# A change to a kernel

A Trainium2 kernel in Tile for eight cores. Each change is traced through the code before it is run; then its result is given, and at the end why.

## The inputs

From the reference program:

~~~python
D_MODEL = 1024
BATCH = 1
SEQ = 512
DEPTH = 1
DEC_BATCH = 1
DEC_SEQ = 1024
PAST_LEN = 128
GRID_W = 64
NA_HEADS = 8
NA_HEAD_DIM = D_MODEL // 16
NA_WIDTH = NA_HEADS * NA_HEAD_DIM
NA_KH_MAX = 8
NA_KW = 16
GLA_HEADS = 4
GLA_KEY_WIDTH = D_MODEL // 4
GLA_VAL_WIDTH = D_MODEL // 2
GLA_DK = GLA_KEY_WIDTH // GLA_HEADS
GLA_DV = GLA_VAL_WIDTH // GLA_HEADS
GLA_GATE_RANK = 16
GLA_GATE_NORMALIZER = 16.0
GLA_CHUNK = 16
D_FF = 4 * D_MODEL
RMS_EPS = 1e-6
IN_WIDTHS = (NA_WIDTH, NA_WIDTH, NA_WIDTH, GLA_KEY_WIDTH, GLA_KEY_WIDTH, GLA_VAL_WIDTH, GLA_VAL_WIDTH, GLA_GATE_RANK, GLA_GATE_RANK, D_MODEL, D_MODEL)
D_IN = sum(IN_WIDTHS)
kernel_name = 'hybrid_na_gla_encoder'
_first_inputs = setup_float32
_narrow_inputs = setup_float32
~~~

The reference program's inputs, by name, type and shape, before any split over the cores:

~~~text
x_prompt: bfloat16 [1, 512, 1024]
x_sample: bfloat16 [1, 1024, 1024]
norm_mix_g: bfloat16 [1, 1024]
w_in: bfloat16 [1, 1024, 5152]
b_in: bfloat16 [1, 5152]
na_rpb: bfloat16 [1, 8, 15, 31]
gk_fwd_w: bfloat16 [1, 16, 256]
gk_fwd_b: bfloat16 [1, 256]
gk_bwd_w: bfloat16 [1, 16, 256]
gk_bwd_b: bfloat16 [1, 256]
gla_norm_g: bfloat16 [1, 128]
w_br_na: bfloat16 [1, 512, 1024]
w_br_gla: bfloat16 [1, 512, 1024]
w_out: bfloat16 [1, 1024, 1024]
norm_mlp_g: bfloat16 [1, 1024]
w_up: bfloat16 [1, 1024, 4096]
w_down: bfloat16 [1, 4096, 1024]
norm_final_g: bfloat16 [1024]
~~~

## The kernel

This version passes the check below. Parts that the changes do not touch are left out, as marked.

~~~python
import concourse.bass as bass
import concourse.tile as tile
from concourse import mybir
from concourse.masks import make_identity
BF = mybir.dt.bfloat16
F32 = mybir.dt.float32
ACT = mybir.ActivationFunctionType
OP = mybir.AluOpType
AX = mybir.AxisListType
EPS = 1e-6
NEG = -1.0e30
ALL = ("core_a", "core_b", "hbm")
def input_shard_spec():
    return {
        "x_prompt": (None, ALL, None),
        "x_sample": (None, ALL, None),
        "na_rpb": (None, ALL, None, None),
        "gk_fwd_w": (None, None, ("core_a", "core_b")),
        "gk_bwd_w": (None, None, ("core_a", "core_b")),
        "gk_fwd_b": (None, ("core_a", "core_b")),
        "gk_bwd_b": (None, ("core_a", "core_b")),
    }
def kernel(tc, ins, outs):
    nc = tc.nc
    PE, DV, SC, GP, SY = nc.tensor, nc.vector, nc.scalar, nc.gpsimd, nc.sync
    groups = [list(range(8))]
    cst = tc.tile_pool(name="cst", bufs=1)
    wp = tc.tile_pool(name="wp", bufs=4)
    sb_cm = tc.tile_pool(name="sb", bufs=1)
    rot_cm = tc.tile_pool(name="rot", bufs=2)
    psp = tc.tile_pool(name="psp", bufs=1, space=bass.MemoryType.PSUM)
    dr = tc.tile_pool(name="dr", bufs=1, space=bass.MemoryType.DRAM)
    with cst as cst, wp as wp, psp as psp, dr as dr:
        sb = sb_cm.__enter__()
        rot = rot_cm.__enter__()
        def mmps():
            return psp.tile([128, 512], F32, name="mm", bufs=3)
        def tpps():
# ... lines 39 to 146 stand in the diff
            bias_rows(1, r, 1, (r - 4) * 32, 3, 0)
# ... lines 148 to 153 stand in the diff
            SC.activation(out=junk[:n], in_=x[:], func=ACT.Square, accum_out=ss[:n])
            ms = rot.tile([128, 1], F32, name="ms")
            DV.tensor_scalar(out=ms[:n], in0=ss[:n], scalar1=1.0 / 1024, scalar2=EPS, op0=OP.mult, op1=OP.add)
            rs = rot.tile([128, 1], F32, name="rs")
            GP.tensor_tensor(out=rs[:n], in0=ms[:n], in1=mhalf[:n], op=OP.pow)
            un = rot.tile([128, 1024], BF, name="ee", bufs=3)
            DV.tensor_scalar(out=un[:n], in0=x[:], scalar1=rs[:n], scalar2=None, op0=OP.mult)
            return un
# ... lines 162 to 174 stand in the diff
            for hf in range(2):
                ps = tpps()
                pv = ps[:].rearrange("p (k t) -> p k t", k=4)
                for k in range(4):
                    kk = hf * 4 + k
                    PE.transpose(pv[:, k, 64:192], ts[:, kk * 128:(kk + 1) * 128], idn[:])
                    PE.transpose(pv[:, k, 0:64], tp_[:64, kk * 128:(kk + 1) * 128], idn[:64, :64])
                evac(hf, pv)
        def ev_u(hf, pv):
            for k in range(4):
                kk = hf * 4 + k
                if k % 2 == 0:
                    DV.tensor_scalar(out=uT[:, kk, :], in0=pv[:, k, 0:192], scalar1=col[:, kk:kk + 1], scalar2=None, op0=OP.mult)
                else:
                    SC.activation(out=uT[:, kk, :], in_=pv[:, k, 0:192], func=ACT.Copy, scale=col[:, kk:kk + 1])
        def ev_x(hf, pv):
            SC.copy(out=xT[:, hf * 4:hf * 4 + 4, :], in_=pv[:, :, 0:192])
        tok_to_feat(uns, unp, ev_u)
        def proj(ps, lhs):
            for k in range(8):
                PE.matmul(ps, lhsT=lhs(k), rhs=uT[:, k, :], start=k == 0, stop=k == 7)
# ... lines 196 to 204 stand in the diff
        def half_evac(eng, out, pz, a, bcol, scale):
            ap = pz[a * 64:a * 64 + 64, 0:192]
            bc_ = col[a * 64:a * 64 + 64, bcol:bcol + 1]
            if len(out.shape) == 3:
                ap = ap.unsqueeze(1).to_broadcast([64, out.shape[1], 192])
            if eng is SC and scale == 1.0:
                SC.activation(out=out, in_=ap, func=ACT.Identity, bias=bc_)
            else:
                DV.tensor_scalar(out=out, in0=ap, scalar1=bc_, scalar2=scale, op0=OP.add, op1=OP.mult)
        for j in range(4):
            pz = mmps()
            proj(pz[:, 0:192], lambda k: uz[:, 0, k, j * 128:(j + 1) * 128])
            for a in range(2):
                g = 2 * (j % 2) + a
                pr = slice(0, 64) if j < 2 else slice(64, 128)
                half_evac(DV if j < 2 else SC, sA[pr, 2 * g:2 * g + 2, 0, :], pz, a, 20 + j, 0.125 if j < 2 else 1.0)
        for i in range(2):
            for j in range(4):
                pz = mmps()
# ... lines 224 to 234 stand in the diff
                proj(pz[:, 0:192], lambda k: uq[:, i, k, j * 128:(j + 1) * 128])
                for a in range(2):
# ... lines 237 to 244 stand in the diff
            proj(pz[:, 0:192], lambda k: uz[:, 1, k, g * 128:(g + 1) * 128])
            gg = rot.tile([128, 192], F32, name="gg")
            DV.tensor_scalar(out=gg[:], in0=pz[:, 0:192], scalar1=col[:, 28 + g:29 + g], scalar2=None, op0=OP.add)
# ... lines 248 to 254 stand in the diff
                    pz = mmps()
                    proj(pz[:, 0:192], lambda k: ug[i][:, j, k, f * 128:(f + 1) * 128])
# ... lines 257 to 397 stand in the diff
            for j in range(4):
                n = g * 4 + j
# ... lines 400 to 438 stand in the diff
            pv = ps[:].rearrange("p (n t) -> p n t", t=128)
# ... lines 440 to 447 stand in the diff
                ng = 2 if rk == 0 else 3
                nkey = ng * 128
                ks = slice(W0[w], W0[w] + 32)
                if rk == 0:
                    kvw, g0 = nkp[:, :, ks], 0
                else:
                    k0 = (rk - 1) * 4
# ... lines 455 to 461 stand in the diff
                sm = rot.tile([128, 1], F32, name="sm")
                SC.activation(out=P[:, 0:nkey], in_=sp[:, 0:nkey], func=ACT.Exp, bias=mx[:], accum_out=sm[:])
                rc = rot.tile([128, 1], F32, name="rc")
                DV.reciprocal(out=rc[:], in_=sm[:])
                DV.tensor_scalar(out=P[:, 0:nkey], in0=P[:, 0:nkey], scalar1=rc[:], scalar2=None, op0=OP.mult)
                pt = tpps()
                for j in range(ng):
                    PE.transpose(pt[:, j * 128:(j + 1) * 128], P[:, j * 128:(j + 1) * 128], idn[:])
                PT = rot.tile([128, 384], BF, name="PT")
                DV.tensor_copy(out=PT[:, 0:nkey], in_=pt[:, 0:nkey])
                po = atps()
                for j in range(ng):
                    PE.matmul(po[0:64, 0:128], lhsT=vn[:, w, g0 + j, :], rhs=PT[:, j * 128:(j + 1) * 128], start=j == 0, stop=j == ng - 1)
                if rk == 0:
                    SC.copy(out=sB[0:64, :, 16 * w:16 * w + 16], in_=po[0:64, 0:128].rearrange("p (r c) -> p r c", c=16))
                else:
                    s0 = (rk - 1) * 4
                    for par in range(2):
                        a = 64 + par * 64 + 16 * w
                        SC.copy(out=sB[0:64, s0:s0 + 4, a:a + 16],
                                in_=po[0:64, 0:128].rearrange("p (s two c) -> p s two c", two=2, c=16)[:, :, par, :])
        RB = sb.tile([128, 8, 192], BF, name="RB")
        with tc.collective(replica_groups=groups, shared_outs=[RB[:]], sems=1) as cc:
            (r0,) = cc.sems
            n1 = cc.remote_dma_broadcast_einops(RB[:], sB[:], remote_sem=r0, rearrange="R p S f -> S p R f")
            cc.wait_inc(r0, n1, acquire=[RB[:]])
        nao = cst.tile([128, 4, 192], BF, name="nao")
        glo = cst.tile([128, 4, 192], BF, name="glo")
        RBv = RB[:].rearrange("p (j two) t -> p j two t", two=2)
        for hf in range(2):
            DV.tensor_copy(out=glo[hf * 64:hf * 64 + 64], in_=RBv[64:128, :, hf, :])
            DV.tensor_copy(out=nao[hf * 64:hf * 64 + 64], in_=RBv[0:64, :, hf, :])
        rot_cm.__exit__(None, None, None)
        sb_cm.__exit__(None, None, None)
        sb_cm = tc.tile_pool(name="sb2", bufs=1, reuse_waits="tile")
        rot_cm = tc.tile_pool(name="rot2", bufs=2, reuse_waits="tile")
        sb = sb_cm.__enter__()
        rot = rot_cm.__enter__()
        cnt = [0]
        def wnext():
            cnt[0] += 1
            if cnt[0] <= 4:
                return sb.tile([128, 2, 8, 512], BF, name=f"w2_{cnt[0]}")
            return wunit()
        uup = []
# ... lines 507 to 520 stand in the diff
        rg = sb.tile([128, 4, 192], F32, name="rg")
        gln = sb.tile([128, 4, 192], BF, name="gln")
        for hf in range(2):
            ps = atps()
            PE.matmul(ps[:, 0:384], lhsT=ones[:], rhs=sqg[:, 2 * hf:2 * hf + 2, :], start=True, stop=True)
            rv = rg[:, 2 * hf:2 * hf + 2, :]
            SC.activation(out=rv, in_=ps[:, 0:384].rearrange("p (a t) -> p a t", a=2), func=ACT.Ln, scale=1.0 / 128, bias=epsc[:])
            SC.activation(out=rv, in_=rv, func=ACT.Exp, scale=-0.5)
        DV.scalar_tensor_tensor(out=gln[:], in0=glo[:], scalar=gn05[:], in1=rg[:], op0=OP.mult, op1=OP.mult)
        DV.tensor_tensor(out=gln[:], in0=gln[:], in1=sil[:], op=OP.mult)
        mg = sb.tile([128, 8, 192], BF, name="mg")
        ubv = [ubr[:, i].rearrange("p k c -> p (k c)").rearrange("p (k c) -> p k c", k=4) for i in range(2)]
        for f_ in range(8):
            ps = mmps()
            for i, src in enumerate((nao, gln)):
                for k in range(4):
                    PE.matmul(ps[:, i * 192:(i + 1) * 192], lhsT=ubv[i][:, k, f_ * 128:(f_ + 1) * 128], rhs=src[:, k, :], start=k == 0, stop=k == 3)
            mt = rot.tile([128, 2, 192], BF, name="mt")
            DV.scalar_tensor_tensor(out=mt[:], in0=tg[:, f_], scalar=1.0, in1=ps[:, 0:384].rearrange("p (a t) -> p a t", a=2), op0=OP.add, op1=OP.mult)
            DV.tensor_tensor(out=mg[:, f_, :], in0=mt[:, 0, :], in1=mt[:, 1, :], op=OP.add)
        h1 = sb.tile([128, 8, 192], F32, name="h1")
        psn = atps()
        for f_ in range(8):
            ps = mmps()
            for k in range(8):
                PE.matmul(ps[:, 0:192], lhsT=uo[:, f_ // 4, k, (f_ % 4) * 128:(f_ % 4 + 1) * 128], rhs=mg[:, k, :], start=k == 0, stop=k == 7)
            DV.scalar_tensor_tensor(out=h1[:, f_, :], in0=ps[:, 0:192], scalar=0.5, in1=xT[:, f_, :], op0=OP.mult, op1=OP.add)
            sq = rot.tile([128, 192], BF, name="sq")
            SC.activation(out=sq[:], in_=h1[:, f_, :], func=ACT.Square)
            PE.matmul(psn[:, 0:192], lhsT=ones[:], rhs=sq[:], start=f_ == 0, stop=f_ == 7)
        rn = sb.tile([128, 192], F32, name="rn")
        SC.activation(out=rn[:], in_=psn[:, 0:192], func=ACT.Ln, scale=1.0 / 1024, bias=epsc[:])
        SC.activation(out=rn[:], in_=rn[:], func=ACT.Exp, scale=-0.5)
        u2 = sb.tile([128, 8, 192], BF, name="u2")
        for f_ in range(8):
            DV.scalar_tensor_tensor(out=u2[:, f_, :], in0=h1[:, f_, :], scalar=col[:, 48 + f_:49 + f_], in1=rn[:], op0=OP.mult, op1=OP.mult)
        hd = sb.tile([128, 32, 192], BF, name="hd")
        for f_ in range(32):
            ps = mmps()
            u = uup[f_ // 8]
            for k in range(8):
                PE.matmul(ps[:, 0:192], lhsT=u[:, (f_ // 4) % 2, k, (f_ % 4) * 128:(f_ % 4 + 1) * 128], rhs=u2[:, k, :], start=k == 0, stop=k == 7)
            rl_ = rot.tile([128, 192], BF, name="rl_")
            SC.activation(out=rl_[:], in_=ps[:, 0:192], func=ACT.Relu)
            DV.tensor_tensor(out=hd[:, f_, :], in0=rl_[:], in1=rl_[:], op=OP.mult)
        pts, ptp = tpps(), tpps()
        pss, psq = atps(), atps()
        udv = [[u[:, j].rearrange("p k c -> p (k c)").rearrange("p (k c) -> p k c", k=4) for j in range(2)] for u in udn]
        for f_ in range(8):
            ps = mmps()
            for k in range(32):
                PE.matmul(ps[:, 0:192], lhsT=udv[k // 8][(k // 4) % 2][:, k % 4, f_ * 128:(f_ + 1) * 128], rhs=hd[:, k, :], start=k == 0, stop=k == 31)
            h2 = rot.tile([128, 192], F32, name="h2")
            DV.tensor_tensor(out=h2[:], in0=ps[:, 0:192], in1=h1[:, f_, :], op=OP.add)
            sq = rot.tile([128, 192], BF, name="sq")
            SC.activation(out=sq[:], in_=h2[:], func=ACT.Square)
            hg = rot.tile([128, 192], BF, name="hg")
            DV.tensor_scalar(out=hg[:], in0=h2[:], scalar1=col[:, 56 + f_:57 + f_], scalar2=None, op0=OP.mult)
            PE.matmul(pss[:, 0:1], lhsT=sq[:, 64:192], rhs=ones[:, 0:1], start=f_ == 0, stop=f_ == 7)
            PE.matmul(psq[0:64, 0:1], lhsT=sq[:, 0:64], rhs=ones[:, 0:1], start=f_ == 0, stop=f_ == 7)
            PE.transpose(pts[:, f_ * 128:(f_ + 1) * 128], hg[:, 64:192], idn[:])
            PE.transpose(ptp[0:64, f_ * 128:(f_ + 1) * 128], hg[:, 0:64], idn[:])
# ... lines 583 to 593 left out
        with tc.collective(replica_groups=groups, shared_outs=[Es[:], Ep[:]], sems=2) as cc:
            ra, rb = cc.sems
            n1 = cc.remote_dma_broadcast_einops(Es[:], Os[:], remote_sem=ra, repeat="R p f -> S p R f")
            n2 = cc.remote_dma_broadcast_einops(Ep[:], Op[:], remote_sem=rb, repeat="R p f -> S p R f")
            cc.wait_inc(ra, n1, acquire=[Es[:]])
            cc.wait_inc(rb, n2, acquire=[Ep[:]])
        for r in range(8):
            SY.dma_start(out=outs[1][0, r * 128:(r + 1) * 128, :], in_=Es[:, r, :])
        SY.dma_start(out=outs[0][0].rearrange("(r t) d -> t r d", t=64), in_=Ep[:])
        rot_cm.__exit__(None, None, None)
        sb_cm.__exit__(None, None, None)
~~~

## The check

Each version is built for the chip and then run in the instruction-level simulator with its race detector on. The run must end, and the outputs must be finite and agree with the reference within bounds. A version can fail by a data race, a semaphore race, a deadlock, NaN or inf, wrong values, a read of memory that it has not written, or a refusal by the build. The simulator fills memory that was never written with NaN and refuses most reads of bytes that still belong to an earlier tile. Tile gives a tile its slot at its first write; tiles of one tag take their slots in the order in which the code first writes them, while other ready work may be reordered; a deadlock over slots is found when the kernel is built.

## Change 1, to the kernel above

~~~diff
--- before.py
+++ after.py
@@ -39,108 +39,96 @@
             return psp.tile([128, 1024], BF, name="tp", bufs=2)
         def atps():
             return psp.tile([128, 512], F32, name="at", bufs=3)
+        idn = cst.tile([128, 128], BF, name="idn")
+        make_identity(nc, idn[:])
+        V = cst.tile([128, 128], BF, name="V")
+        GP.memset(V[64:96, :], 0.0)
         xs = cst.tile([128, 1024], BF, name="xs")
         xp = cst.tile([64, 1024], BF, name="xp")
         SY.dma_start(out=xs[:], in_=ins["x_sample"][0])
         SY.dma_start(out=xp[:], in_=ins["x_prompt"][0])
-        V = cst.tile([128, 128], BF, name="V")
-        GP.memset(V[:], 0.0)
         b = ins["b_in"]
-        def brow(r0, n, c0, src):
-            GP.dma_start(out=V[r0:r0 + n, c0:c0 + src.shape[1]], in_=src)
-        def b2(c0, n, w):
-            return b[0:1, c0:c0 + n * w].rearrange("o (n w) -> (o n) w", w=w)
+        gw = cst.tile([32, 128], BF, name="gw")
+        GP.memset(gw[:], 0.0)
+        def rows(t):
+            return t.rearrange("o (n w) -> (o n) w", w=128)
+        SC.dma_start(out=V[0:8, :], in_=rows(ins["norm_mix_g"][0:1, :]))
+        SC.dma_start(out=V[8:32, :], in_=rows(b[0:1, 0:3072]))
+        GP.dma_start(out=V[65:66, 0:32], in_=b[0:1, 3072:3104])
+        SY.dma_start(out=V[32:48, :], in_=rows(b[0:1, 3104:5152]))
+        SC.dma_start(out=V[48:56, :], in_=rows(ins["norm_mlp_g"][0:1, :]))
+        SY.dma_start(out=V[56:64, :], in_=ins["norm_final_g"].rearrange("(n w) -> n w", w=128))
+        GP.dma_start(out=V[64:65, :], in_=ins["gla_norm_g"][0:1, :])
+        GP.dma_start(out=V[66:67, 0:64], in_=ins["gk_fwd_b"][0:1, :])
+        GP.dma_start(out=V[66:67, 64:128], in_=ins["gk_bwd_b"][0:1, :])
+        GP.dma_start(out=gw[0:16, 0:64], in_=ins["gk_fwd_w"][0])
+        GP.dma_start(out=gw[16:32, 64:128], in_=ins["gk_bwd_w"][0])
+        hist = []
+        def wdma(out, in_):
+            d = SY.dma_start(out=out, in_=in_)
+            if len(hist) >= 3:
+                tc.add_manual_dep(d.ins, hist[-3].ins.name, mybir.DependencyInfo(mybir.DependencyClass.Sync, mybir.DependencyReason.DATA), reason="pace")
+            hist.append(d)
+        w_in = ins["w_in"][0]
+        def load8(u, src, c0):
+            for h_ in range(2):
+                wdma(u[:, 4 * h_:4 * h_ + 4, :], src[512 * h_:512 * h_ + 512, c0:c0 + 512].rearrange("(k p) c -> p k c", p=128))
+        def as4(u):
+            return u.rearrange("p k c -> p (k c)").rearrange("p (k c) -> p k c", k=4)
+        def load4(u, src):
+            for h_ in range(2):
+                wdma(as4(u)[:, 2 * h_:2 * h_ + 2, :], src[256 * h_:256 * h_ + 256, :].rearrange("(k p) c -> p k c", p=128))
         def wunit():
             return wp.tile([128, 2, 8, 512], BF, name="w")
-        w_in = ins["w_in"][0]
-        def wcols(src, c0):
-            return src[:, c0:c0 + 512].rearrange("(k p) c -> p k c", p=128)
         uz, uw, uq = wunit(), wunit(), wunit()
         ulr = cst.tile([128, 8, 32], BF, name="ulr")
-        SY.dma_start(out=uz[:, 0], in_=wcols(w_in, 1536))
-        SY.dma_start(out=ulr[:], in_=w_in[:, 3072:3104].rearrange("(k p) c -> p k c", p=128))
-        SY.dma_start(out=uw[:, 0], in_=wcols(w_in, 1024))
-        SY.dma_start(out=uw[:, 1], in_=wcols(w_in, 2048))
-        SY.dma_start(out=uq[:, 0], in_=wcols(w_in, 0))
-        SY.dma_start(out=uq[:, 1], in_=wcols(w_in, 512))
-        SY.dma_start(out=uz[:, 1], in_=wcols(w_in, 2560))
+        load8(uz[:, 0], w_in, 1536)
+        wdma(ulr[:], w_in[:, 3072:3104].rearrange("(k p) c -> p k c", p=128))
+        load8(uw[:, 1], w_in, 2048)
+        load8(uw[:, 0], w_in, 1024)
+        load8(uq[:, 0], w_in, 0)
+        load8(uq[:, 1], w_in, 512)
+        load8(uz[:, 1], w_in, 2560)
         ug = []
         for i in range(2):
             u = wunit()
-            SY.dma_start(out=u[:, 0], in_=wcols(w_in, 3104 + 512 * i))
-            SY.dma_start(out=u[:, 1], in_=wcols(w_in, 4128 + 512 * i))
+            load8(u[:, 0], w_in, 3104 + 512 * i)
+            load8(u[:, 1], w_in, 4128 + 512 * i)
             ug.append(u)
         ubr = wunit()
         for i, n in enumerate(("w_br_na", "w_br_gla")):
-            SY.dma_start(out=ubr[:, i].rearrange("p k c -> p (k c)").rearrange("p (k c) -> p k c", k=4),
-                         in_=ins[n][0].rearrange("(k p) c -> p k c", p=128))
+            load4(ubr[:, i], ins[n][0])
         uo = wunit()
         for i in range(2):
-            SY.dma_start(out=uo[:, i], in_=wcols(ins["w_out"][0], 512 * i))
-        brow(0, 8, 0, ins["norm_mix_g"][0:1, :].rearrange("o (n w) -> (o n) w", w=128))
-        brow(8, 24, 0, b2(0, 24, 128))
-        brow(32, 16, 0, b2(3104, 16, 128))
-        brow(48, 8, 0, ins["norm_mlp_g"][0:1, :].rearrange("o (n w) -> (o n) w", w=128))
-        brow(56, 8, 0, ins["norm_final_g"].rearrange("(n w) -> n w", w=128))
-        brow(64, 1, 0, ins["gla_norm_g"][0:1, :])
-        brow(65, 1, 0, b[0:1, 3072:3104])
-        brow(66, 1, 0, ins["gk_fwd_b"][0:1, :])
-        brow(66, 1, 64, ins["gk_bwd_b"][0:1, :])
-        gw = cst.tile([32, 128], BF, name="gw")
-        GP.memset(gw[:], 0.0)
-        GP.dma_start(out=gw[0:16, 0:64], in_=ins["gk_fwd_w"][0])
-        GP.dma_start(out=gw[16:32, 64:128], in_=ins["gk_bwd_w"][0])
-        idn = cst.tile([128, 128], BF, name="idn")
-        make_identity(nc, idn[:])
+            load8(uo[:, i], ins["w_out"][0], 512 * i)
         ones = cst.tile([128, 128], BF, name="ones")
         GP.memset(ones[:], 1.0)
         mhalf = cst.tile([128, 1], F32, name="mhalf")
         GP.memset(mhalf[:], -0.5)
         epsc = cst.tile([128, 1], F32, name="epsc")
         GP.memset(epsc[:], EPS)
-        sg16 = cst.tile([128, 1], F32, name="sg16")
-        GP.memset(sg16[0:64, :], 1.0 / 16)
-        GP.memset(sg16[64:128, :], -1.0 / 16)
-        mexc = cst.tile([128, 1], F32, name="mexc")
-        GP.memset(mexc[0:64, :], 0.0)
-        GP.memset(mexc[64:128, :], -1.0)
-        qsc = cst.tile([128, 1], F32, name="qsc")
-        GP.memset(qsc[0:64, :], 0.125)
-        GP.memset(qsc[64:128, :], 1.0)
-        onesT = sb.tile([128, 1024], BF, name="onesT", tag="st")
-        GP.memset(onesT[:], 1.0)
-        trif = cst.tile([128, 128], BF, name="trif")
-        trib = cst.tile([128, 128], BF, name="trib")
-        GP.affine_select(out=trif[:], in_=ones[:], pattern=[[1, 128]], compare_op=OP.is_ge, fill=0.0, base=0, channel_multiplier=-1)
-        GP.affine_select(out=trib[:], in_=ones[:], pattern=[[-1, 128]], compare_op=OP.is_ge, fill=0.0, base=0, channel_multiplier=1)
-        T1 = dr.tile([16, 3 * 15 * 32], BF, name="T1")
-        ngt = rot.tile([16, 1440], BF, name="ee", bufs=3)
+        rl = 1440
+        T1 = dr.tile([16, rl], BF, name="T1")
+        ngt = rot.tile([16, rl], BF, name="ee", bufs=3)
         GP.memset(ngt[:], NEG)
         GP.dma_start(out=T1[:], in_=ngt[:])
-        rl = 1440
         t1 = T1[:]
-        rp = ins["na_rpb"]
-        rps = rp[0, 0]
+        rps = ins["na_rpb"][0, 0]
         def d_ap(c0, n, bk, off, cstep):
             return bass.AP(t1.tensor, t1.offset + c0 * rl + bk * 480 + off, [[rl + cstep, n], [32, 15], [1, 16]])
         def s_ap(idx, n, cstep):
             return bass.AP(rps.tensor, rps.offset + idx, [[cstep, n], [31, 15], [1, 16]])
-        for c in range(8):
-            GP.dma_start(out=d_ap(c, 1, 0, 0, 0), in_=s_ap(15 - c, 1, 0))
+        GP.dma_start(out=d_ap(0, 8, 0, 0, 0), in_=s_ap(15, 8, -1))
         GP.dma_start(out=d_ap(8, 8, 0, 0, 1), in_=s_ap(7, 8, 0))
         GP.dma_start(out=d_ap(0, 16, 1, 0, 1), in_=s_ap(7, 16, 0))
         GP.dma_start(out=d_ap(0, 8, 2, 8, 1), in_=s_ap(7, 8, 0))
-        for c in range(8, 16):
-            GP.dma_start(out=d_ap(c, 1, 2, 16, 0), in_=s_ap(15 - c, 1, 0))
+        GP.dma_start(out=d_ap(8, 8, 2, 16, 0), in_=s_ap(7, 8, -1))
         bia = [cst.tile([128, 3, 256 if i == 0 else 384], BF, name=f"bia{i}") for i in range(3)]
         GP.memset(bia[1][:], NEG)
         GP.memset(bia[2][:], NEG)
-        def bsrc(dr0, n, rstep):
-            return bass.AP(t1.tensor, t1.offset + dr0 * 32, [[rstep * 32, n], [rl, 16], [480, 3], [1, 256]])
         def bias_rows(rk, p0, n, off, dr0, rstep):
-            for r in range(n):
-                GP.dma_start(out=bia[rk][(p0 + r) * 16:(p0 + r + 1) * 16, :, off:off + 256],
-                             in_=bass.AP(t1.tensor, t1.offset + (dr0 + rstep * r) * 32, [[rl, 16], [480, 3], [1, 256]]))
+            GP.dma_start(out=bia[rk][p0 * 16:(p0 + n) * 16, :, off:off + 256],
+                         in_=bass.AP(t1.tensor, t1.offset + dr0 * 32, [[rstep * 32, n], [rl, 16], [480, 3], [1, 256]]))
         bias_rows(0, 0, 8, 0, 7, -1)
         bias_rows(1, 0, 5, 0, 7, -1)
         for r in range(5, 8):
@@ -148,6 +136,23 @@
         for r in range(8, 13):
             bias_rows(2, r - 8, 1, (r - 8) * 32, 3, 0)
         bias_rows(2, 5, 3, 128, 2, -1)
+        rmask = cst.tile([128, 12, 128], BF, name="rmask")
+        GP.memset(rmask[:], 1.0)
+        GP.memset(rmask[:, :, 0:1], 0.0)
+        trif = cst.tile([128, 128], BF, name="trif")
+        trib = cst.tile([128, 128], BF, name="trib")
+        GP.affine_select(out=trif[:], in_=ones[:], pattern=[[1, 128]], compare_op=OP.is_ge, fill=0.0, base=0, channel_multiplier=-1)
+        GP.affine_select(out=trib[:], in_=ones[:], pattern=[[-1, 128]], compare_op=OP.is_ge, fill=0.0, base=0, channel_multiplier=1)
+        P1z = sb.tile([128, 12, 128], BF, name="P1z")
+        P2z = sb.tile([128, 12, 128], BF, name="P2z")
+        D1z = sb.tile([128, 12, 2, 128], BF, name="D1z")
+        D2z = sb.tile([128, 12, 2, 128], BF, name="D2z")
+        St = sb.tile([128, 12, 64], F32, name="St")
+        GP.memset(P1z[:, :, 0:64], 0.0)
+        GP.memset(P2z[:, :, 64:128], 0.0)
+        for t in (D1z, D2z):
+            GP.memset(t[:, :, 0, 64:128], 0.0)
+            GP.memset(t[:, :, 1, 0:64], 0.0)
         def norm_tok(x, n):
             junk = rot.tile([128, 1024], BF, name="ee", bufs=3)
             ss = rot.tile([128, 1], F32, name="ss")
@@ -162,13 +167,15 @@
         uns = norm_tok(xs, 128)
         unp = norm_tok(xp, 64)
         vps = tpps()
-        PE.transpose(vps[:, 0:128], V[:], idn[:])
-        col = cst.tile([128, 128], F32, name="col")
-        DV.tensor_copy(out=col[:], in_=vps[:, 0:128])
+        PE.transpose(vps[:, 0:96], V[0:96, :], idn[0:96, 0:96])
+        col = cst.tile([128, 96], F32, name="col")
+        DV.tensor_copy(out=col[:], in_=vps[:, 0:96])
         hb = cst.tile([128, 16], F32, name="hb")
         DV.tensor_scalar(out=hb[:], in0=col[:, 32:48], scalar1=0.5, scalar2=None, op0=OP.mult)
         gn05 = cst.tile([128, 1], F32, name="gn05")
         DV.tensor_scalar(out=gn05[:], in0=col[:, 64:65], scalar1=0.5, scalar2=None, op0=OP.mult)
+        ngkb = cst.tile([128, 1], F32, name="ngkb")
+        DV.tensor_scalar(out=ngkb[:], in0=col[:, 66:67], scalar1=-1.0, scalar2=None, op0=OP.mult)
         uT = cst.tile([128, 8, 192], BF, name="uT")
         xT = cst.tile([128, 8, 192], BF, name="xT")
         def tok_to_feat(ts, tp_, evac):
@@ -196,9 +203,9 @@
         sA = sb.tile([128, 8, 2, 192], BF, name="sA", tag="a6")
         sQ = sb.tile([128, 8, 192], BF, name="sQ", tag="sq")
         sL = sb.tile([32, 192], BF, name="sL")
-        RA = sb.tile([128, 8, 2, 192], BF, name="RA", tag="ra")
-        RQ = sb.tile([128, 8, 192], BF, name="RQ")
-        RL = sb.tile([32, 8, 192], BF, name="RL", tag="rl")
+        RA = sb.tile([128, 2, 1536], BF, name="RA")
+        RQ = sb.tile([128, 1536], BF, name="RQ")
+        RL = sb.tile([32, 1536], BF, name="RL", tag="rl")
         pz = mmps()
         proj(pz[0:32, 0:192], lambda k: ulr[:, k, :])
         DV.tensor_scalar(out=sL[:], in0=pz[0:32, 0:192], scalar1=col[0:32, 65:66], scalar2=None, op0=OP.add)
@@ -224,11 +231,15 @@
                 proj(pz[:, 0:192], lambda k: uw[:, i, k, j * 128:(j + 1) * 128])
                 for a in range(2):
                     half_evac((DV, SC)[a], sA[i * 64:i * 64 + 64, 2 * j + a, 1, :], pz, a, (16, 24)[i] + j, 1.0)
+        SEGS = ((0, 64, 0, 512), (64, 192, 512, 1536))
         with tc.collective(replica_groups=groups, shared_outs=[RL[:], RA[:]], sems=1) as cc:
             (r0,) = cc.sems
-            n1 = cc.remote_dma_broadcast_einops(RL[:], sL[:], remote_sem=r0, repeat="R p f -> S p R f")
-            n2 = cc.remote_dma_broadcast_einops(RA[:].rearrange("p r a f -> p r (a f)"), sA[:].rearrange("p r a f -> p r (a f)"), remote_sem=r0, rearrange="R p S f -> S p R f")
-            cc.wait_inc(r0, n1 + n2, acquire=[RL[:], RA[:]])
+            n_ = 0
+            for a0, a1, b0, b1 in SEGS:
+                n_ += cc.remote_dma_broadcast_einops(RL[:, b0:b1].rearrange("p (r t) -> p r t", r=8), sL[:, a0:a1], remote_sem=r0, repeat="R p t -> S p R t")
+            for a0, a1, b0, b1 in SEGS:
+                n_ += cc.remote_dma_broadcast_einops(RA[:, :, b0:b1].rearrange("p a (r t) -> p a r t", r=8), sA[:, :, :, a0:a1], remote_sem=r0, rearrange="R p S a t -> S p a R t")
+            cc.wait_inc(r0, n_, acquire=[RL[:], RA[:]])
         for i in range(2):
             for j in range(4):
                 pz = mmps()
@@ -237,8 +248,10 @@
                     half_evac((DV, SC)[i], sQ[i * 64:i * 64 + 64, 2 * j + a, :], pz, a, 8 + 4 * i + j, (0.125, 1.0)[i])
         with tc.collective(replica_groups=groups, shared_outs=[RQ[:]], sems=1) as cc:
             (r0,) = cc.sems
-            n1 = cc.remote_dma_broadcast_einops(RQ[:], sQ[:], remote_sem=r0, rearrange="R p S f -> S p R f")
-            cc.wait_inc(r0, n1, acquire=[RQ[:]])
+            n_ = 0
+            for a0, a1, b0, b1 in SEGS:
+                n_ += cc.remote_dma_broadcast_einops(RQ[:, b0:b1].rearrange("p (r t) -> p r t", r=8), sQ[:, :, a0:a1], remote_sem=r0, rearrange="R p S t -> S p R t")
+            cc.wait_inc(r0, n_, acquire=[RQ[:]])
         sil = cst.tile([128, 4, 192], BF, name="sil")
         for g in range(4):
             pz = mmps()
@@ -248,7 +261,7 @@
             tt = rot.tile([128, 192], F32, name="tt")
             SC.activation(out=tt[:], in_=gg[:], func=ACT.Tanh, scale=0.5)
             DV.scalar_tensor_tensor(out=sil[:, g, :], in0=tt[:], scalar=1.0, in1=gg[:], op0=OP.add, op1=OP.mult)
-        tg = cst.tile([128, 8, 2, 192], F32, name="tg")
+        tg = cst.tile([128, 8, 2, 192], BF, name="tg")
         for i in range(2):
             for j in range(2):
                 for f in range(4):
@@ -257,141 +270,94 @@
                     ff = i * 4 + f
                     SC.activation(out=tg[:, ff, j, :], in_=pz[:, 0:192], func=ACT.Tanh, scale=0.5, bias=hb[:, j * 8 + ff:j * 8 + ff + 1])
         tok_to_feat(xs, xp, ev_x)
-        def seq_copy(eng, dst, src):
-            eng.tensor_copy(out=dst[:, 0:512].rearrange("p (r t) -> p r t", r=8), in_=src[:, :, 0:64])
-            eng.tensor_copy(out=dst[:, 512:1536].rearrange("p (r t) -> p r t", r=8), in_=src[:, :, 64:192])
-        qd = sb.tile([128, 1536], BF, name="qd")
-        kd = sb.tile([128, 1536], BF, name="kd")
-        vv = sb.tile([128, 1536], BF, name="vv")
-        nqB = sb.tile([64, 12, 128], BF, name="nqB")
-        vW = sb.tile([128, 4, 24 * 32], BF, name="vW", tag="a6")
-        nk = sb.tile([64, 1536], BF, name="nk")
-        seq_copy(DV, qd[0:64], RA[0:64, :, 0, :])
-        seq_copy(DV, qd[64:128], RA[0:64, :, 0, :])
-        seq_copy(DV, kd[0:64], RA[64:128, :, 0, :])
-        seq_copy(DV, kd[64:128], RA[64:128, :, 0, :])
-        seq_copy(DV, vv[:], RA[:, :, 1, :])
-        zl = rot.tile([128, 1536], F32, name="fd", bufs=4)
-        zm = rot.tile([128, 1536], F32, name="fd", bufs=4)
-        for j, (src, n) in enumerate(((RL[:, :, 0:64], 512), (RL[:, 0:4, 64:192], 512), (RL[:, 4:8, 64:192], 512))):
+        QK1, vv = RA[:, 0], RA[:, 1]
+        QK2 = sb.tile([128, 1536], BF, name="QK2")
+        def ftile():
+            return rot.tile([128, 1536], F32, name="fd", bufs=4)
+        def etile():
+            return rot.tile([128, 1536], BF, name="ee", bufs=3)
+        def v12(t):
+            return t[:].rearrange("p (n t) -> p n t", t=128)
+        def v24(t):
+            return t[:].rearrange("p (n t) -> p n t", t=64)
+        def bc(t, n):
+            return t[:].unsqueeze(2).to_broadcast([128, t.shape[1], n])
+        sp_ = ftile()
+        for j in range(3):
             pz = atps()
-            PE.matmul(pz[:, :], lhsT=gw[:], rhs=src, start=True, stop=True)
             sl = slice(j * 512, (j + 1) * 512)
-            SC.activation(out=zl[:, sl], in_=pz[:], func=ACT.Abs, bias=col[:, 66:67])
-            DV.tensor_scalar(out=zm[:, sl], in0=pz[:], scalar1=col[:, 66:67], scalar2=0.0, op0=OP.add, op1=OP.min)
-        SC.activation(out=zl[:], in_=zl[:], func=ACT.Exp, scale=-1.0)
-        SC.activation(out=zl[:], in_=zl[:], func=ACT.Ln, bias=1.0)
-        DV.tensor_tensor(out=zm[:], in0=zm[:], in1=zl[:], op=OP.subtract)
-        scn = rot.tile([128, 1536], F32, name="fd", bufs=4)
-        DV.tensor_tensor_scan(out=scn[:, 0:512], data0=onesT[:, 0:512], data1=zm[:, 0:512], initial=0.0, op0=OP.mult, op1=OP.add)
-        DV.tensor_tensor_scan(out=scn[:, 512:1536], data0=onesT[:, 0:1024], data1=zm[:, 512:1536], initial=0.0, op0=OP.mult, op1=OP.add)
-        cc_ = rot.tile([128, 1536], F32, name="fd", bufs=4)
-        DV.scalar_tensor_tensor(out=cc_[:], in0=zm[:], scalar=mexc[:], in1=scn[:], op0=OP.mult, op1=OP.add)
-        DV.tensor_scalar(out=cc_[:], in0=cc_[:], scalar1=sg16[:], scalar2=None, op0=OP.mult)
-        bR = sb.tile([128, 12], F32, name="bR")
-        bL = sb.tile([128, 12], F32, name="bL")
+            PE.matmul(pz[:, :], lhsT=gw[:], rhs=RL[:, sl], start=True, stop=True)
+            SC.activation(out=sp_[:, sl], in_=pz[:], func=ACT.Softplus, scale=-1.0, bias=ngkb[:])
+        X = ftile()
+        DV.tensor_tensor_scan(out=X[:], data0=rmask[:].rearrange("p n t -> p (n t)"), data1=sp_[:], initial=0.0, op0=OP.mult, op1=OP.add)
+        bT = sb.tile([128, 12], F32, name="bT")
         bM = sb.tile([128, 12], F32, name="bM")
         bD = sb.tile([128, 24], F32, name="bD")
-        s12 = scn[:].rearrange("p (n t) -> p n t", t=128)
-        s24 = scn[:].rearrange("p (n t) -> p n t", t=64)
-        DV.tensor_scalar(out=bR[:], in0=s12[:, :, 127], scalar1=sg16[:], scalar2=None, op0=OP.mult)
-        DV.tensor_scalar(out=bM[:], in0=s12[:, :, 63], scalar1=sg16[:], scalar2=None, op0=OP.mult)
-        DV.tensor_scalar(out=bD[:], in0=s24[:, :, 31], scalar1=sg16[:], scalar2=None, op0=OP.mult)
-        DV.memset(bL[:], 0.0)
-        DV.tensor_copy(out=bL[:, 1:4], in_=bR[:, 0:3])
-        DV.tensor_copy(out=bL[:, 5:12], in_=bR[:, 4:11])
-        bQ = sb.tile([128, 12], F32, name="bQ")
-        bK = sb.tile([128, 12], F32, name="bK")
-        DV.tensor_copy(out=bQ[0:64], in_=bL[0:64])
-        DV.tensor_copy(out=bQ[64:128], in_=bR[64:128])
-        DV.tensor_copy(out=bK[0:64], in_=bR[0:64])
-        DV.tensor_copy(out=bK[64:128], in_=bL[64:128])
         dc = sb.tile([128, 12], F32, name="dc")
-        DV.tensor_tensor(out=dc[:], in0=bR[:], in1=bL[:], op=OP.subtract)
-        SC.activation(out=dc[:], in_=dc[:], func=ACT.Abs)
-        SC.activation(out=dc[:], in_=dc[:], func=ACT.Exp, scale=-1.0)
-        c12 = cc_[:].rearrange("p (n t) -> p n t", t=128)
-        c24 = cc_[:].rearrange("p (n t) -> p n t", t=64)
-        def bc(t, n):
-            return t[:].unsqueeze(2).to_broadcast([128, t.shape[1], n])
-        def ftile(nm):
-            return rot.tile([128, 1536], F32, name="fd", bufs=4)
-        def etile(nm):
-            return rot.tile([128, 1536], BF, name="ee", bufs=3)
-        qI = sb.tile([128, 1536], BF, name="qI", tag="rl")
-        kE = sb.tile([128, 1536], BF, name="kE")
-        q1 = sb.tile([128, 12, 128], BF, name="q1")
-        k1z = sb.tile([128, 12, 128], BF, name="k1z")
-        qD = sb.tile([128, 1536], BF, name="qD")
-        kDz = sb.tile([128, 12, 2, 128], BF, name="kDz", tag="ra")
-        GP.memset(k1z[:], 0.0)
-        GP.memset(kDz[:], 0.0)
-        v12 = lambda t: t[:].rearrange("p (n t) -> p n t", t=128)
-        f = ftile("k")
-        DV.tensor_tensor(out=v12(f), in0=bc(bK, 128), in1=c12, op=OP.subtract)
-        e = etile("k")
-        SC.activation(out=e[:], in_=f[:], func=ACT.Exp)
-        DV.tensor_tensor(out=kE[:], in0=kd[:], in1=e[:], op=OP.mult)
-        f = ftile("D")
-        DV.tensor_tensor(out=f[:].rearrange("p (n t) -> p n t", t=64), in0=c24, in1=bc(bD, 64), op=OP.subtract)
-        DV.tensor_scalar(out=f[:], in0=f[:], scalar1=40.0, scalar2=-40.0, op0=OP.min, op1=OP.max)
-        e = etile("D")
-        SC.activation(out=e[:], in_=f[:], func=ACT.Exp)
-        DV.tensor_tensor(out=qD[:], in0=qd[:], in1=e[:], op=OP.mult)
-        e = etile("D2")
-        SC.activation(out=e[:], in_=f[:], func=ACT.Exp, scale=-1.0)
-        for hf in range(2):
-            sl = slice(hf * 64, hf * 64 + 64)
-            DV.tensor_tensor(out=kDz[:, :, hf, sl], in0=v12(kd)[:, :, sl], in1=v12(e)[:, :, sl], op=OP.mult)
-        f = ftile("1")
-        DV.tensor_tensor(out=v12(f), in0=c12, in1=bc(bM, 128), op=OP.subtract)
-        SC.activation(out=f[:], in_=f[:], func=ACT.Abs)
-        e = etile("1")
-        SC.activation(out=e[:], in_=f[:], func=ACT.Exp, scale=-1.0)
-        DV.tensor_tensor(out=q1[0:64, :, 64:128], in0=v12(qd)[0:64, :, 64:128], in1=v12(e)[0:64, :, 64:128], op=OP.mult)
-        DV.tensor_tensor(out=q1[64:128, :, 0:64], in0=v12(qd)[64:128, :, 0:64], in1=v12(e)[64:128, :, 0:64], op=OP.mult)
-        DV.tensor_tensor(out=k1z[0:64, :, 0:64], in0=v12(kd)[0:64, :, 0:64], in1=v12(e)[0:64, :, 0:64], op=OP.mult)
-        DV.tensor_tensor(out=k1z[64:128, :, 64:128], in0=v12(kd)[64:128, :, 64:128], in1=v12(e)[64:128, :, 64:128], op=OP.mult)
-        f = ftile("q")
-        DV.tensor_tensor(out=v12(f), in0=c12, in1=bc(bQ, 128), op=OP.subtract)
-        e = etile("q")
-        SC.activation(out=e[:], in_=f[:], func=ACT.Exp)
-        DV.tensor_tensor(out=qI[:], in0=qd[:], in1=e[:], op=OP.mult)
+        GP.tensor_copy(out=bT[:], in_=v12(X)[:, :, 127])
+        GP.tensor_copy(out=bM[:], in_=v12(X)[:, :, 63])
+        DV.tensor_copy(out=bD[:, 0:24], in_=v24(X)[:, :, 31])
+        for n in range(12):
+            pass
+        DV.tensor_tensor(out=X[64:128, :], in0=X[64:128, :], in1=sp_[64:128, :], op=OP.subtract)
+        btr = bT[64:128, :]
+        GP.tensor_copy(out=dc[0:64, :], in_=bT[0:64, :])
+        for lo, L in ((0, 4), (4, 8)):
+            for i in range(L):
+                GP.tensor_copy(out=dc[64:128, lo + i:lo + i + 1], in_=bT[64:128, lo + L - 1 - i:lo + L - i])
+        SC.activation(out=dc[:], in_=dc[:], func=ACT.Exp, scale=-1.0 / 16)
+        GP.tensor_copy(out=QK2[0:64, :], in_=QK1[64:128, :])
+        GP.tensor_copy(out=QK2[64:128, :], in_=QK1[0:64, :])
+        P1 = sb.tile([128, 1536], BF, name="P1", tag="rl")
+        P2 = sb.tile([128, 1536], BF, name="P2")
+        e = etile()
+        SC.activation(out=e[:], in_=X[:], func=ACT.Exp, scale=-1.0 / 16)
+        DV.tensor_tensor(out=P1[:], in0=QK1, in1=e[:], op=OP.mult)
+        f = ftile()
+        DV.tensor_tensor(out=v12(f), in0=v12(X), in1=bc(bT, 128), op=OP.subtract)
+        e = etile()
+        SC.activation(out=e[:], in_=f[:], func=ACT.Exp, scale=1.0 / 16)
+        DV.tensor_tensor(out=P2[:], in0=QK2[:], in1=e[:], op=OP.mult)
+        q1v = QK1.rearrange("p (n t) -> p n t", t=128)
+        f = ftile()
+        DV.tensor_tensor(out=v24(f), in0=v24(X), in1=bc(bD, 64), op=OP.subtract)
+        DV.tensor_scalar(out=f[:], in0=f[:], scalar1=640.0, scalar2=-640.0, op0=OP.min, op1=OP.max)
+        for sgn, dst, src in ((-1.0, D1z, q1v), (1.0, D2z, v12(QK2))):
+            e = etile()
+            SC.activation(out=e[:], in_=f[:], func=ACT.Exp, scale=sgn / 16)
+            for hf in range(2):
+                sl = slice(hf * 64, hf * 64 + 64)
+                DV.tensor_tensor(out=dst[:, :, hf, sl], in0=src[:, :, sl], in1=v12(e)[:, :, sl], op=OP.mult)
+        f = ftile()
+        DV.tensor_tensor(out=v12(f)[:, :, 0:64], in0=v12(X)[:, :, 0:64], in1=bc(bM, 64), op=OP.subtract)
+        DV.tensor_tensor(out=v12(f)[:, :, 64:128], in0=bc(bM, 64), in1=v12(X)[:, :, 64:128], op=OP.subtract)
+        e = etile()
+        SC.activation(out=e[:], in_=f[:], func=ACT.Exp, scale=1.0 / 16)
+        DV.tensor_tensor(out=P1z[:, :, 64:128], in0=q1v[:, :, 64:128], in1=v12(e)[:, :, 64:128], op=OP.mult)
+        DV.tensor_tensor(out=P2z[:, :, 0:64], in0=v12(QK2)[:, :, 0:64], in1=v12(e)[:, :, 0:64], op=OP.mult)
         vT = sb.tile([128, 12, 64], BF, name="vT")
         kT = sb.tile([128, 12, 128], BF, name="kT")
-        for h0 in (0, 8):
-            n = min(8, 12 - h0)
-            ps = tpps()
-            pv = ps[:].rearrange("p (n t) -> p n t", t=128)
-            for j in range(n):
-                PE.transpose(pv[:, j, :], vv[:, (h0 + j) * 128:(h0 + j + 1) * 128], idn[:])
-            SC.copy(out=vT[:, h0:h0 + n, :], in_=pv[:, 0:n, 64:128])
-        for h0 in (0, 8):
-            n = min(8, 12 - h0)
-            ps = tpps()
-            pv = ps[:].rearrange("p (n t) -> p n t", t=128)
-            for j in range(n):
-                PE.transpose(pv[:, j, :], kE[:, (h0 + j) * 128:(h0 + j + 1) * 128], idn[:])
-            SC.copy(out=kT[:, h0:h0 + n, :], in_=pv[:, 0:n, :])
-        kv = []
-        for h0 in (0, 8):
-            n = min(8, 12 - h0)
+        for src, dst, c0 in ((vv, vT[:], 64), (P1[:], kT[:, :, 64:128], 64), (P2[:], kT[:, :, 0:64], 0)):
+            for h0 in (0, 8):
+                n = min(8, 12 - h0)
+                ps = tpps()
+                pv = ps[:].rearrange("p (n t) -> p n t", t=128)
+                for j in range(n):
+                    PE.transpose(pv[:, j, :], src[:, (h0 + j) * 128:(h0 + j + 1) * 128], idn[:])
+                SC.copy(out=dst[:, h0:h0 + n, :], in_=pv[:, 0:n, c0:c0 + 64])
+        for lo, L in ((0, 4), (4, 8)):
             ps = atps()
             pv = ps[:].rearrange("p (n t) -> p n t", t=64)
-            for j in range(n):
-                PE.matmul(pv[:, j, :], lhsT=kT[:, h0 + j, :], rhs=vT[:, h0 + j, :], start=True, stop=True)
-            for j in range(n):
-                kv.append(pv[:, j, :])
-        St = sb.tile([128, 12, 64], F32, name="St", tag="st")
-        GP.memset(St[:], 0.0)
-        for lo, hi in ((0, 4), (4, 12)):
-            for i in range(hi - lo - 1):
-                n = lo + i
-                DV.scalar_tensor_tensor(out=St[0:64, n + 1, :], in0=St[0:64, n, :], scalar=dc[0:64, n:n + 1], in1=kv[n][0:64], op0=OP.mult, op1=OP.add)
-                n = hi - 1 - i
-                DV.scalar_tensor_tensor(out=St[64:128, n - 1, :], in0=St[64:128, n, :], scalar=dc[64:128, n:n + 1], in1=kv[n][64:128], op0=OP.mult, op1=OP.add)
+            for i in range(L - 1):
+                nf, nb_ = lo + i, lo + L - 1 - i
+                PE.matmul(pv[0:64, i, :], lhsT=kT[:, nf, 0:64], rhs=vT[:, nf, :], start=True, stop=True)
+                PE.matmul(pv[64:128, i, :], lhsT=kT[:, nb_, 64:128], rhs=vT[:, nb_, :], start=True, stop=True)
+            DV.tensor_copy(out=St[:, lo + 1, :], in_=pv[:, 0, :])
+            for i in range(1, L - 1):
+                DV.scalar_tensor_tensor(out=St[:, lo + i + 1, :], in0=St[:, lo + i, :], scalar=dc[:, lo + i:lo + i + 1], in1=pv[:, i, :], op0=OP.mult, op1=OP.add)
         Sb = sb.tile([128, 12, 64], BF, name="Sb")
-        SC.copy(out=Sb[:], in_=St[:])
+        SC.copy(out=Sb[:, 1:4], in_=St[:, 1:4])
+        SC.copy(out=Sb[:, 5:12], in_=St[:, 5:12])
         sB = sb.tile([128, 8, 192], BF, name="sB", tag="sq")
         for g in range(3):
             pf, pb, po = atps(), atps(), atps()
@@ -400,39 +366,43 @@
                 fv, bv = pf[:, j * 128:(j + 1) * 128], pb[:, j * 128:(j + 1) * 128]
                 for hf in range(2):
                     sl = slice(hf * 64, hf * 64 + 64)
-                    ts = slice(n * 128 + hf * 64, n * 128 + hf * 64 + 64)
-                    PE.matmul(fv[:, sl], lhsT=kDz[0:64, n, hf, :], rhs=qD[0:64, ts], start=True, stop=hf == 0)
+                    PE.matmul(fv[:, sl], lhsT=D2z[0:64, n, hf, :], rhs=D1z[0:64, n, hf, sl], start=True, stop=hf == 0)
                     if hf == 1:
-                        PE.matmul(fv[:, sl], lhsT=k1z[0:64, n, :], rhs=q1[0:64, n, sl], start=False, stop=True)
+                        PE.matmul(fv[:, sl], lhsT=P2z[0:64, n, :], rhs=P1z[0:64, n, sl], start=False, stop=True)
                 for hf in range(2):
                     sl = slice(hf * 64, hf * 64 + 64)
-                    ts = slice(n * 128 + hf * 64, n * 128 + hf * 64 + 64)
-                    PE.matmul(bv[:, sl], lhsT=kDz[64:128, n, hf, :], rhs=qD[64:128, ts], start=True, stop=hf == 1)
+                    PE.matmul(bv[:, sl], lhsT=D1z[64:128, n, hf, :], rhs=D2z[64:128, n, hf, sl], start=True, stop=hf == 1)
                     if hf == 0:
-                        PE.matmul(bv[:, sl], lhsT=k1z[64:128, n, :], rhs=q1[64:128, n, sl], start=False, stop=True)
+                        PE.matmul(bv[:, sl], lhsT=P1z[64:128, n, :], rhs=P2z[64:128, n, sl], start=False, stop=True)
             af = rot.tile([128, 4, 128], BF, name="af")
             ab = rot.tile([128, 4, 128], BF, name="ab")
             DV.tensor_tensor(out=af[:], in0=pf[:].rearrange("p (n t) -> p n t", t=128), in1=trif[:].unsqueeze(1).to_broadcast([128, 4, 128]), op=OP.mult)
             DV.tensor_tensor(out=ab[:], in0=pb[:].rearrange("p (n t) -> p n t", t=128), in1=trib[:].unsqueeze(1).to_broadcast([128, 4, 128]), op=OP.mult)
+            lo, L = (0, 4) if g == 0 else (4, 8)
             for j in range(4):
                 n = g * 4 + j
+                i = n - lo
                 ov = po[0:64, j * 128:(j + 1) * 128]
-                PE.matmul(ov, lhsT=Sb[:, n, :], rhs=qI[:, n * 128:(n + 1) * 128], start=True, stop=False)
-                PE.matmul(ov, lhsT=vT[:, n, :], rhs=af[:, j, :], start=False, stop=False)
-                PE.matmul(ov, lhsT=vT[:, n, :], rhs=ab[:, j, :], start=False, stop=True)
+                cs = slice(n * 128, (n + 1) * 128)
+                todo = [(vT[:, n, :], af[:, j, :]), (vT[:, n, :], ab[:, j, :])]
+                if i > 0:
+                    todo.append((Sb[0:64, n, :], P1[0:64, cs]))
+                if i < L - 1:
+                    todo.append((Sb[64:128, lo + L - 1 - i, :], P2[64:128, cs]))
+                for m, (l_, r_) in enumerate(todo):
+                    PE.matmul(ov, lhsT=l_, rhs=r_, start=m == 0, stop=m == len(todo) - 1)
             if g == 0:
                 SC.copy(out=sB[64:128, :, 0:64], in_=po[0:64, :].rearrange("p (r t) -> p r t", r=8))
             else:
                 SC.copy(out=sB[64:128, (g - 1) * 4:g * 4, 64:192], in_=po[0:64, :].rearrange("p (r t) -> p r t", r=4))
-        DV.tensor_copy(out=nqB[:, 0:4, :].rearrange("p w (r c) -> p r w c", c=16), in_=RQ[0:64, :, 0:64].rearrange("p r (w c) -> p r w c", c=16))
-        for i in range(2):
-            for par in range(2):
-                DV.tensor_copy(out=nqB[:, 4 + 4 * i:8 + 4 * i, :].rearrange("p w (s two c) -> p s two w c", two=2, c=16)[:, :, par],
-                               in_=RQ[0:64, 4 * i:4 * i + 4, 64 + par * 64:128 + par * 64].rearrange("p r (w c) -> p r w c", c=16))
-        seq_copy(DV, nk[:], RQ[64:128])
+        nqB = sb.tile([128, 12, 128], BF, name="nqB")
+        vW = sb.tile([128, 4, 24 * 32], BF, name="vW", tag="a6")
+        for i in range(3):
+            DV.tensor_copy(out=nqB[64:128, 4 * i:4 * i + 4, :].rearrange("p w (r c) -> p r w c", c=16),
+                           in_=RQ[0:64, 512 * i:512 * i + 512].rearrange("p (r w c) -> p r w c", w=4, c=16))
         W0 = (0, 8, 24, 32)
         vn = sb.tile([128, 4, 6, 64], BF, name="vn")
-        vvr = vv[:].rearrange("p (r c) -> p r c", c=64)
+        vvr = vv.rearrange("p (r c) -> p r c", c=64)
         for w in range(4):
             DV.tensor_copy(out=vW[:, w].rearrange("p (r c) -> p r c", c=32), in_=vvr[:, :, W0[w]:W0[w] + 32])
             ps = tpps()
@@ -440,8 +410,8 @@
             for gi in range(6):
                 PE.transpose(pv[:, gi, :], vW[:, w, gi * 128:(gi + 1) * 128], idn[:])
             SC.copy(out=vn[:, w], in_=pv[:, 0:6, 0:64])
-        nkp = nk[:, 0:512].rearrange("p (r c) -> p r c", c=64)
-        nks = nk[:, 512:1536].rearrange("p (r c) -> p r c", c=64)
+        nkp = RQ[64:128, 0:512].rearrange("p (r c) -> p r c", c=64)
+        nks = RQ[64:128, 512:1536].rearrange("p (r c) -> p r c", c=64)
         for rk in range(3):
             for w in range(4):
                 bk = (0, 1, 1, 2)[w]
@@ -455,7 +425,7 @@
                     kvw, g0 = nks[:, k0:k0 + 12, ks], 2 + (rk - 1)
                 sp = atps()
                 PE.matmul(sp[:, 0:nkey], lhsT=idn[:], rhs=bia[rk][:, bk, :], start=True, stop=False)
-                PE.matmul(sp[:, 0:nkey], lhsT=nqB[:, rk * 4 + w, :], rhs=kvw, start=False, stop=True)
+                PE.matmul(sp[:, 0:nkey], lhsT=nqB[64:128, rk * 4 + w, :], rhs=kvw, start=False, stop=True)
                 mx = rot.tile([128, 1], F32, name="mx")
                 DV.tensor_reduce(out=mx[:], in_=sp[:, 0:nkey], axis=AX.X, op=OP.max, negate=True)
                 P = rot.tile([128, 384], BF, name="P")
@@ -507,14 +477,13 @@
         for i in range(4):
             u = wnext()
             for j in range(2):
-                SY.dma_start(out=u[:, j], in_=wcols(ins["w_up"][0], 1024 * i + 512 * j))
+                load8(u[:, j], ins["w_up"][0], 1024 * i + 512 * j)
             uup.append(u)
         udn = []
         for i in range(4):
             u = wnext()
             for j in range(2):
-                SY.dma_start(out=u[:, j].rearrange("p k c -> p (k c)").rearrange("p (k c) -> p k c", k=4),
-                             in_=ins["w_down"][0, (2 * i + j) * 512:(2 * i + j + 1) * 512, :].rearrange("(k p) c -> p k c", p=128))
+                load4(u[:, j], ins["w_down"][0, (2 * i + j) * 512:(2 * i + j + 1) * 512, :])
             udn.append(u)
         sqg = sb.tile([128, 4, 192], BF, name="sqg")
         DV.tensor_tensor(out=sqg[:], in0=glo[:], in1=glo[:], op=OP.mult)
~~~

### Trace

1. The hunks, in order.
 - Setup: `V` is zeroed only on rows 64:96 and filled over three DMA queues. `gw` and `idn` move. Weight loads are split in two (`load8`, `load4`) and paced by `wdma`. `uw[:, 1]` loads before `uw[:, 0]`. `sg16`, `mexc`, `qsc`, `onesT` go. `T1` and `bias_rows` DMAs are merged.
 - After the bias rows: `rmask`, `P1z`, `P2z`, `D1z`, `D2z` are allocated and partly zeroed, and `St` is allocated.
 - `col` shrinks to 96 columns; `ngkb` is new.
 - `RA`, `RQ`, `RL` become sequence-ordered; broadcasts run over `SEGS`.
 - `tg` becomes bf16.
 - GLA: Softplus, a chunk-reset scan, `QK2`, `P1` (tag `rl`), `P2`, `dc`, states in `at` banks, `Sb`, and an output sum of up to four matmuls in `po`.
 - Attention reads `RQ` directly; `nqB` uses partitions 64:128.
 - The MLP loads use the new helpers.

2. `V`. The transpose reads `V[0:96, :]`. DMAs write rows 0:8, 8:32, 32:48, 48:56, 56:64 in full. Rows 64:96 come from `GP.memset(V[64:96, :], 0.0)`, then 64, 65 (32 columns) and 66. All 96 rows are written. The highest column of `col` read is 66, under 96. `ngkb` reads column 66, whose halves are the two gate biases. Closed.

3. Weight pacing. From the fourth load on, load m depends on load m-3, which is earlier in code. Units `uz`, `uw`, `uq`, `ug[0]` fill the four `wp` slots, and `ug[1]` waits for the first release among them. Every load that `uz`, `uw` or `uq` needs lies before that wait, so each edge points backwards and no cycle forms. Halves 0:4 and 4:8 of k cover `load8`; halves 0:2 and 2:4 cover `load4`.

4. Bias table. `s_ap(15, 8, -1)` with `d_ap(0, 8, 0, 0, 0)` gives source 15-c for c=0..7, as the loop did. `s_ap(7, 8, -1)` gives 7..0 for c=8..15. The smallest index is 0, in bounds. `bias_rows(0, 0, 8, 0, 7, -1)` takes source rows 7..0. Its destination has shape [128, 3, 256] and its source [8, 16, 3, 256], equal counts in equal order. Whether the builder accepts unequal ranks with equal counts is not shown; no finding rests on it.

5. Collectives. `RL` segments cover columns 0:512 and 512:1536, and `sL` columns 0:64 and 64:192. For rank 7, prompt columns are 448:512 and sample columns 1408:1536. `RA` follows the same map for both `a`. `n_` sums four sends before `wait_inc(r0, n_, ...)`; `RQ` sums two. Each wait asks for the complete total, so no partial total passes. Closed.

6. Gates. `sp_` = softplus(-(z+b)). `rmask` is 0 at each chunk's first token and 1 elsewhere, so `X` is an inclusive sum per chunk. `bT`, `bM`, `bD` are read before `X[64:128]` is made exclusive, and Tile tracks that write after read. Forward: `P1`=q·exp(-X/16), `P2`=k·exp((X-T)/16). Backward: `P1`=k·exp(-X'/16), `P2`=q·exp((X'-T)/16). Both agree with the recurrence, and their exponents are at most 0. Clipping at ±640, divided by 16, is the former ±40. `ACT.Softplus` is not among the functions the Trainium skill names, though its list is open.

7. Zero-padded operands. `D1z[:, :, 0, 64:128]` and `[.., 1, 0:64]` are zeroed and the other halves computed; likewise `D2z`. `P1z` has zeros in 0:64 and values in 64:128; `P2z` the reverse. `fv` reads `P2z[0:64, n, :]` and `P1z[0:64, n, 64:128]`; `bv` reads `P1z[64:128, n, :]` and `P2z[64:128, n, 0:64]`. Everything read is written. `pf` gets only row tile 0 and `pb` only row tile 64, in separate PSUM tiles.

8. States. For lo=4, L=8: i=0 takes forward chunk 4 and backward chunk 11 into `St[:, 5]`; i=3 takes 7 and 8 into `St[:, 8]`; i=6 takes 10 and 5 into `St[:, 11]`. `dc[64:128, lo+i]` holds chunk lo+L-1-i, matching. `pv` uses at most 7 of 8 columns. Its two writes have K=128 and go to disjoint partition halves, which are column tiles. `St[:, 0]` and `St[:, 4]` stay unwritten, but `Sb` copies only 1:4 and 5:12, and reads obey `i > 0` and `i < L - 1`. Closed.

9. Output sum, g=0, one bank `po`. For j=0: two K=128 matmuls, then only `Sb[64:128, 3, :]` with `P2[64:128, cs]`. For j=1: K=128 twice, then `(Sb[0:64, n, :], P1[0:64, cs])`, then `(Sb[64:128, lo + L - 1 - i, :], P2[64:128, cs])`. For j=3 only the lower one. At j=1, and at every chunk that is neither first nor last in its sequence, two K=64 matmuls follow one another from partitions 0 and 64, that is, row tiles 0 and 64. Both write `ov = po[0:64, j * 128:(j + 1) * 128]`, the same bank, quadrants and 128 fp32 columns. Does anything order them?

10. Both run on TensorE, so Tile gives queue order only. The Trainium skill's PSUM page says different row tiles must not access one bank at the same time, that software must synchronise them, and that two such writes in one bank and quadrant raise a collision at four or more fp32 columns. The TensorE page says matmuls in distinct row groups start about 4 ns apart and overlap. No semaphore or full-array matmul stands between these two. The former code used one K=128 matmul, `lhsT=Sb[:, n, :]`, so this pair is new. The suspicion follows through to a PSUM bank conflict, provided the detector models row tiles.

11. Attention. `nqB[64:128]` is filled for i=0..2, and `RQ[64:128]` supplies keys on the same partitions. The bias matmul has K=128 and spans the whole array, so it is no second row tile of the same mode. `RQ[0:64, 512*i:...]` in (r, w, c) gives eight rows by four windows by 16, matching (r c). `vv` is `RA[:, 1]` already in sequence order.

12. Slots and space. `fd` has four slots and five uses: the last `f` takes the slot of `sp_`, whose last reader is the subtraction. `P1` takes `RL`'s slot after the third gate matmul. `vW` takes `sA`'s after the broadcast. No cycle. `rmask` adds 3 KiB, and `tg` gives back 6 KiB while the separate q, k, v copies vanish; no sum is needed.

13. Weighing. Indices, waits, first writes and the gate algebra close. Two builder points stay open, the unequal DMA ranks and Softplus. The one documented fault is the back-to-back pair of row tiles into `po`, present on every run. The forecast is a PSUM bank conflict, with real doubt whether the detector reports two writes of one engine; if it does not, the version probably passes.

Verdict before the run: it fails with a data race (chance of passing: 42 in 100).

### Result

The version was refused by the build.

~~~text
ValueError: I-182: neuron-cc cannot compile the DMA traced at kernel.py:147. Its source access pattern on na_rpb is [[-1, 8], [31, 15], [1, 16]] ([step, count] in elements, after Bass reshaped it to match the other side), starting at element 15. Dim 0 has a step of -1, and only a later dim may step backwards through DRAM. Issue one DMA for each step of dim 0, or copy in forward order and reorder afterwards (a matmul with a flipped identity reverses the partitions of finite values).
~~~

## Why change 1 failed

Another version passed the same check. Against the failing version (the hunks that bear on the fault; 4 others are left out):

~~~diff
--- before.py
+++ after.py
@@ -114,28 +114,25 @@
         GP.dma_start(out=T1[:], in_=ngt[:])
         t1 = T1[:]
         rps = ins["na_rpb"][0, 0]
-        def d_ap(c0, n, bk, off, cstep):
-            return bass.AP(t1.tensor, t1.offset + c0 * rl + bk * 480 + off, [[rl + cstep, n], [32, 15], [1, 16]])
-        def s_ap(idx, n, cstep):
-            return bass.AP(rps.tensor, rps.offset + idx, [[cstep, n], [31, 15], [1, 16]])
-        GP.dma_start(out=d_ap(0, 8, 0, 0, 0), in_=s_ap(15, 8, -1))
-        GP.dma_start(out=d_ap(8, 8, 0, 0, 1), in_=s_ap(7, 8, 0))
-        GP.dma_start(out=d_ap(0, 16, 1, 0, 1), in_=s_ap(7, 16, 0))
-        GP.dma_start(out=d_ap(0, 8, 2, 8, 1), in_=s_ap(7, 8, 0))
-        GP.dma_start(out=d_ap(8, 8, 2, 16, 0), in_=s_ap(7, 8, -1))
+        def t1_put(c0, n, bk, off, cstep, idx, sstep):
+            GP.dma_start(out=bass.AP(t1.tensor, t1.offset + c0 * rl + bk * 480 + off, [[32, 15], [rl + cstep, n], [1, 16]]),
+                         in_=bass.AP(rps.tensor, rps.offset + idx, [[31, 15], [sstep, n], [1, 16]]))
+        t1_put(0, 8, 0, 0, 0, 15, -1)
+        t1_put(8, 8, 0, 0, 1, 7, 0)
+        t1_put(0, 16, 1, 0, 1, 7, 0)
+        t1_put(0, 8, 2, 8, 1, 7, 0)
+        t1_put(8, 8, 2, 16, 0, 7, -1)
         bia = [cst.tile([128, 3, 256 if i == 0 else 384], BF, name=f"bia{i}") for i in range(3)]
         GP.memset(bia[1][:], NEG)
         GP.memset(bia[2][:], NEG)
-        def bias_rows(rk, p0, n, off, dr0, rstep):
-            GP.dma_start(out=bia[rk][p0 * 16:(p0 + n) * 16, :, off:off + 256],
-                         in_=bass.AP(t1.tensor, t1.offset + dr0 * 32, [[rstep * 32, n], [rl, 16], [480, 3], [1, 256]]))
-        bias_rows(0, 0, 8, 0, 7, -1)
-        bias_rows(1, 0, 5, 0, 7, -1)
-        for r in range(5, 8):
-            bias_rows(1, r, 1, (r - 4) * 32, 3, 0)
-        for r in range(8, 13):
-            bias_rows(2, r - 8, 1, (r - 8) * 32, 3, 0)
-        bias_rows(2, 5, 3, 128, 2, -1)
+        def bias_row(rk, p, off, dr):
+            GP.dma_start(out=bia[rk][p * 16:(p + 1) * 16, :, off:off + 256],
+                         in_=bass.AP(t1.tensor, t1.offset + dr * 32, [[rl, 16], [480, 3], [1, 256]]))
+        for r in range(8):
+            bias_row(0, r, 0, 7 - r)
+        for r in range(16):
+            dr, rs = (7 - r, 0) if r < 5 else ((3, r - 4) if r < 13 else (15 - r, 8))
+            bias_row(1 + r // 8, r % 8, (rs - 4 * (r // 8)) * 32, dr)
         rmask = cst.tile([128, 12, 128], BF, name="rmask")
         GP.memset(rmask[:], 1.0)
         GP.memset(rmask[:, :, 0:1], 0.0)
~~~

The build stops at `GP.dma_start(out=d_ap(0, 8, 0, 0, 0), in_=s_ap(15, 8, -1))`. `s_ap` builds `[[cstep, n], [31, 15], [1, 16]]`, so `cstep=-1`, `n=8` and `idx=15` give `[[-1, 8], [31, 15], [1, 16]]` from element 15, exactly as printed in the message. The deciding rule comes from the message: dim 0 of a DMA's DRAM pattern may not step backwards; a later dim may.

The same form stands in `s_ap(7, 8, -1)` and in the three `bias_rows` calls with `rstep=-1`, whose leading source step over `T1` is `-1 * 32 = -32`. The message names only the first; the others are likely to meet the same rule (not run).

The kernel before the change looped, one DMA per `c` or `r`, with `n=1` and step 0 for the reversed copies, or with no row dim at all; that protected it.

The repair cures this. `t1_put` puts `[31, 15]` outermost on the source and `[32, 15]` on the destination, so the backward step becomes dim 1, and `bias_row` copies a single row per DMA. Same elements, legal patterns.

On a chip. The build refuses this version, so no program exists and nothing reaches a chip.

The trace in hindsight. Step 4 stood on the right lines. It read `s_ap(15, 8, -1)` as "source 15-c for c=0..7", found the smallest index 0 "in bounds", and never asked whether a negative step may lead a DMA's pattern. Legality was assumed from index range and element count, and attention went to the unequal ranks of `bias_rows`. `[[cstep, n], ...]` with `cstep=-1`, and `[[rstep * 32, n], ...]` with `rstep=-1`, show the backward leading dims; the removed loops with one DMA per `c` and per `r` hinted that the reversal was what had to be split.

Steps 9, 10 and 13 forecast a bank conflict from the two K=64 matmuls into `po`. The code facts there hold, but the build ended earlier, so that race is not run. Step 13 listed two open builder points and left out the one that stopped the build, the backward step in the leading dim. The counts in steps 5, 8 and 12 stand on recounting.

To carry over. When a loop of single-row DMAs is merged into one DMA that reverses rows, check the sign of dim 0 in the DRAM access pattern as well as its bounds: the build's message allows a backward step only in a later dim.
